# A change to a kernel

A Trainium2 kernel in raw Bass. Each change is traced through the code before it is run; then its result is given, and at the end why.

## The inputs

From the reference program:

~~~python
D_MODEL = 1024
BATCH = 1
SEQ = 512
DEPTH = 2
GRID_W = 64
CTX_LEN = 256
HEAD_DIM = 64
RET_HEADS = 4
RET_W = RET_HEADS * HEAD_DIM
ATT_Q_HEADS = 8
ATT_KV_HEADS = 2
ATT_GROUP = ATT_Q_HEADS // ATT_KV_HEADS
ATT_W = ATT_Q_HEADS * HEAD_DIM
KV_W = ATT_KV_HEADS * HEAD_DIM
CM_GROUPS = 4
CM_CH = 64
CM_W = CM_GROUPS * CM_CH
MIX_W = RET_W + ATT_W + CM_W
IN_SPLITS = (RET_W, RET_W, RET_W, RET_W, ATT_W, KV_W, KV_W, CM_W, CM_W)
IN_W = 4 * RET_W + ATT_W + 2 * KV_W + 2 * CM_W
CHUNK = 128
WINDOW = 128
BLOCK = 128
FFN_HID = -(-8 * D_MODEL // (3 * 256)) * 256
ROPE_BASE = 10000.0
AX_PAIRS = HEAD_DIM // 4
EPS = 1e-6
kernel_name = 'hymba_style_retention_swa_gmlp_dit_trunk'
F32 = jnp.float32
_drawn_inputs = setup_inputs
def setup_inputs(seed: int = 0) -> dict:
    key = jax.random.key(seed)
    ks = jax.random.split(key, 22)
    nrm = lambda k, shape, s: jax.random.normal(k, shape, F32) * s
    base_logit = jnp.log(jnp.exp2(5.0 + jnp.arange(RET_HEADS, dtype=F32)) - 1.0)
    return {
        'x': nrm(ks[0], (BATCH, SEQ, D_MODEL), 1.0),
        'c': nrm(ks[1], (BATCH, D_MODEL), 1.0),
        'ctx': nrm(ks[2], (BATCH, CTX_LEN, D_MODEL), 1.0),
        'c_ctx': nrm(ks[3], (D_MODEL,), 1.0),
        'w_mod': nrm(ks[4], (DEPTH, D_MODEL, 6 * D_MODEL), 0.5 * D_MODEL ** -0.5),
        'b_mod': nrm(ks[5], (DEPTH, 6 * D_MODEL), 0.02),
        'norm1_g': 1.0 + nrm(ks[6], (DEPTH, D_MODEL), 0.02),
        'norm2_g': 1.0 + nrm(ks[7], (DEPTH, D_MODEL), 0.02),
        'w_in': nrm(ks[8], (DEPTH, D_MODEL, IN_W), D_MODEL ** -0.5),
        'ret_decay_f': base_logit + nrm(ks[9], (DEPTH, RET_HEADS), 0.1),
        'ret_decay_b': base_logit + nrm(ks[10], (DEPTH, RET_HEADS), 0.1),
        'ret_norm_g': 1.0 + nrm(ks[11], (DEPTH, RET_W), 0.02),
        'attn_sink': nrm(ks[12], (DEPTH, ATT_Q_HEADS), 0.5),
        'cm_norm_g': 1.0 + nrm(ks[13], (DEPTH, CM_W), 0.02),
        'cm_w_s': nrm(ks[14], (DEPTH, CM_GROUPS, CHUNK, CHUNK), CHUNK ** -0.5),
        'cm_b_s': 1.0 + nrm(ks[15], (DEPTH, CM_GROUPS, CHUNK), 0.1),
        'w_out': nrm(ks[16], (DEPTH, MIX_W, D_MODEL), MIX_W ** -0.5),
        'w_gate': nrm(ks[17], (DEPTH, D_MODEL, FFN_HID), D_MODEL ** -0.5),
        'w_up': nrm(ks[18], (DEPTH, D_MODEL, FFN_HID), D_MODEL ** -0.5),
        'w_down': nrm(ks[19], (DEPTH, FFN_HID, D_MODEL), FFN_HID ** -0.5),
        'final_norm_g': 1.0 + nrm(ks[20], (D_MODEL,), 0.02),
    }
def setup_inputs(seed=0):
    import zlib
    import numpy as np
    out = dict(_drawn_inputs(seed))
    spreads = {}
    factors = {'norm1_g': 6.922,
     'norm2_g': 6.584,
     'ret_norm_g': 8.0,
     'attn_sink': 8.0,
     'cm_norm_g': 8.0,
     'cm_b_s': 3.667,
     'final_norm_g': 2.953}
    for name, (base, spread) in spreads.items():
        noise = np.random.default_rng([zlib.crc32(name.encode()), seed]).standard_normal(out[name].shape)
        drawn = base * np.exp(spread * noise) if base else spread * noise
        out[name] = __import__('jax').numpy.asarray(drawn.astype(out[name].dtype))
    for name, factor in factors.items():
        out[name] = (out[name] * factor).astype(out[name].dtype)
    return out
~~~

## The kernel

This version passes the check below. Parts that the changes do not touch are left out, as marked.

~~~python
from contextlib import ExitStack
import concourse.bass as bass
from concourse import mybir
F32 = mybir.dt.float32
F32R = mybir.dt.float32r
ALU = mybir.AluOpType
ACT = mybir.ActivationFunctionType
AX_X = mybir.AxisListType.X
P = 128
D = 1024
KC = D // P
DEPTH = 2
SX = 512
SC = 256
NT = SX + SC
# ... lines 16 to 18 left out
FFN = 2816
FSTEPS = FFN // 256
# ... lines 21 to 23 left out
PANELS = ["rv", "rk", "akav", "rq", "cv", "cu", "aq0", "aq1", "rg"]
PANEL_COL = {"rv": C_RV, "rk": C_RK, "akav": C_AK, "rq": C_RQ, "cv": C_CV, "cu": C_CU, "rg": C_RG}
NP_IN = len(PANELS)
# ... lines 27 to 34 left out
        self.eng, self.sem, self.n, self.shift = eng, sem, 0, 0
# ... lines 36 to 45 left out
def trunk(nc, x, c, ctx_in, c_ctx, w_mod, b_mod, norm1_g, norm2_g, w_in, ret_decay_f, ret_decay_b, ret_norm_g,
          attn_sink, cm_norm_g, cm_w_s, cm_b_s, w_out, w_gate, w_up, w_down, final_norm_g, consts, out):
    stack = ExitStack()
    with stack:
# ... lines 50 to 52 left out
        def sem(name):
            if name not in sems:
                sems[name] = stack.enter_context(nc.semaphore(name))
            return sems[name]
# ... lines 57 to 63 left out
        K = sb("consts_sb", [P, K_ALL])
# ... lines 65 to 67 left out
        raw = [sb(f"raw{i}", [P, 2048]) for i in range(2)]
        wh = [sb(f"wh{i}", [P, 2, 1024], F32R) for i in range(2)]
        wl = [sb(f"wl{i}", [P, 2, 1024], F32R) for i in range(2)]
# ... lines 71 to 75 left out
        modrow = sb("modrow", [4, 512])
# ... lines 77 to 86 left out
        sel = K[0:4, K_SEL:K_SEL + 2]
# ... lines 88 to 121 left out
        ps = stack.enter_context(nc.psum_tensor("ps", [P, 8, 512], F32))
# ... lines 123 to 130 left out
        A_IN = [0, NP_IN + 4 + FSTEPS]
        A_OUT = [a + NP_IN for a in A_IN]
        A_GATE = [a + 4 for a in A_OUT]
        N_MODB = 2 * NP_IN
        B_UP = [N_MODB, N_MODB + FSTEPS]
        J_IN, J_FFN = 4, 4 + NP_IN
        block = stack.enter_context(nc.Block())
        @block.sync
        def _(sp):
            def startup_panel(q):
                dst = [raw[0], raw[1], raw_s][q % 3]
                J, half = q // 2, q % 2
                sp.dma_start(dst[:, :].rearrange("p (j n) -> p j n", j=4),
                             mod_v[0][:, 4 * half:4 * half + 4, 512 * J:512 * J + 512]).then_inc(sem(f"st_ld{q % 3}"), 16)
            sp.dma_start(crow[:, 0, :], c[0].rearrange("(p j) -> p j", j=KC)).then_inc(sem("ld_c"), 16)
            sp.dma_start(crow[:, 1, :], c_ctx.rearrange("(p j) -> p j", j=KC)).then_inc(sem("ld_c"), 16)
            sp.dma_start(K[:, :], consts).then_inc(sem("ld_k"), 16)
            sp.dma_start(xin[:, 0:4, :], x[0].rearrange("(t p) d -> p t d", p=P)).then_inc(sem("ld_x"), 16)
            for q in range(3):
                startup_panel(q)
            sp.dma_start(xin[:, 4:6, :], ctx_in[0].rearrange("(t p) d -> p t d", p=P)).then_inc(sem("ld_ctx"), 16)
            rows = 0
            for v, n in ((norm1_g.rearrange("l (k p) -> (l k) p", p=P), 16), (norm2_g.rearrange("l (k p) -> (l k) p", p=P), 16),
                         (final_norm_g.rearrange("(k p) -> k p", p=P), 8), (ret_norm_g.rearrange("l (k p) -> (l k) p", p=P), 4),
                         (cm_norm_g.rearrange("l (k p) -> (l k) p", p=P), 4)):
                sp.dma_start(rows_a[rows:rows + n, :], v).then_inc(sem("ld_small"), 16)
                rows += n
            sp.dma_start(rows_b[:, :], b_mod.rearrange("l (k p) -> (l k) p", p=P)).then_inc(sem("ld_small"), 16)
            sp.dma_start(dec[:, 0:8], ret_decay_f.rearrange("l h -> (l h)").partition_broadcast(P)).then_inc(sem("ld_small"), 16)
            sp.dma_start(dec[:, 8:16], ret_decay_b.rearrange("l h -> (l h)").partition_broadcast(P)).then_inc(sem("ld_small"), 16)
            sp.dma_start(sinkb[:, :], attn_sink.rearrange("l h -> (l h)").partition_broadcast(P)).then_inc(sem("ld_small"), 16)
            sp.dma_start(cws[:, :, :], cm_w_s.rearrange("l g p q -> p (l g) q")).then_inc(sem("ld_small"), 16)
            for l in range(DEPTH):
                for g in range(4):
                    sp.dma_start(bsb[64 * (g % 2):64 * (g % 2) + 64, l, g // 2, :],
                                 cm_b_s[l, g].partition_broadcast(64)).then_inc(sem("ld_small"), 16)
            for q in range(3, 8):
                sp.wait_ge(sem("st_hi"), q - 2)
                sp.wait_ge(sem("st_lo"), q - 2)
                startup_panel(q)
            def a_free(a, first=False):
# ... lines 172 to 179 stand in the diff
                name = PANELS[p]
                if name.startswith("aq"):
                    for h in range(2):
                        q = 2 * int(name[2]) + h
                        for part in range(2):
                            col = C_AQ + HD * (q + 4 * part)
                            at = P * h + HD * part
                            sp.dma_start(dst[:, :, at:at + HD], win_v[l][:, :, col:col + HD]).then_inc(sem(f"ld_in{l}"), 16)
                else:
                    sp.dma_start(dst, win_v[l][:, :, PANEL_COL[name]:PANEL_COL[name] + 256]).then_inc(sem(f"ld_in{l}"), 16)
            def load_modb(b):
                b_free(b, first=(b == 0))
                J, half = J_IN + b // 2, b % 2
                l, Jl = J // 12, J % 12
                sp.dma_start(raw[1][:, :].rearrange("p (j n) -> p j n", j=4),
                             mod_v[l][:, 4 * half:4 * half + 4, 512 * Jl:512 * Jl + 512]).then_inc(sem("ld_modb"), 16)
            def load_out(l, p):
                a_free(A_OUT[l] + p)
                dst = raw[0][:, :].rearrange("p (k n) -> p k n", k=KC)
                cols = slice(256 * p, 256 * p + 256)
                sp.dma_start(dst[:, 0:2, :], wout_v[l][:, 0:2, cols]).then_inc(sem(f"ld_out{l}"), 16)
                for part in range(2):
                    rows = w_out[l, 256 + 256 * part:512 + 256 * part, cols].rearrange("(k p) n -> p k n", p=HD)
                    sp.dma_start(dst[64 * part:64 * part + 64, 2:6, :], rows).then_inc(sem(f"ld_out{l}"), 16)
                sp.dma_start(dst[:, 6:8, :], wout_v[l][:, 6:8, cols]).then_inc(sem(f"ld_out{l}"), 16)
            def load_ffn(l, s):
# ... lines 206 to 212 stand in the diff
                if not first:
                    sp.wait_ge(sem(f"hiD{l}"), 2 * s)
                    sp.wait_ge(sem(f"loD{l}"), 2 * s)
                sp.dma_start(raw_d[:, :].rearrange("p (k n) -> p k n", k=2),
                             down_v[l][:, bass.ds(2 * s, 2), :]).then_inc(sem(f"ld_down{l}"), 16)
            def load_modm(s, half, first=False):
                if not first:
                    sp.wait_ge(sem("hiM"), 4 * s + 2 * half)
                    sp.wait_ge(sem("loM"), 4 * s + 2 * half)
                sp.dma_start(raw_m[:, :].rearrange("p (j n) -> p j n", j=4),
                             mod_v[1][:, 4 * half:4 * half + 4, bass.ds(512 * (s + 1), 512)]).then_inc(sem("ld_modm"), 16)
            load_in(0, 0)
            load_modb(0)
            for p in range(NP_IN):
                load_modb(2 * p + 1)
                if p + 1 < NP_IN:
                    load_in(0, p + 1)
                    load_modb(2 * p + 2)
            for l in range(DEPTH):
                if l:
                    for p in range(NP_IN):
# ... lines 234 to 237 left out
                sp.wait_ge(sem("use_a"), 2 * A_GATE[l])
# ... lines 239 to 242 left out
                with sp.Fori(1, FSTEPS) as s:
# ... lines 244 to 248 left out
            for t in range(4):
                sp.wait_ge(sem("fin_evac"), 2 * t + 2)
                sp.dma_start(out[0, P * t:P * t + P, :], otok[:, t, :]).then_inc(sem("stored"), 16)
            sp.wait_ge(sem("stored"), 64)
        @block.gpsimd
        def _(pool):
            def lo(dst, src, hi, done):
                nc.gpsimd.tensor_tensor(dst, src, hi.bitcast(F32), ALU.subtract).then_inc(sem(done), 1)
            def raw_half(buf, h):
                return buf[:, :].rearrange("p (k j n) -> p j k n", k=KC, j=2)[:, h]
            def slot_half(t, h):
                return t[:, h, :].rearrange("p (k n) -> p k n", k=KC)
            def lo_a(a, h):
                pool.wait_ge(sem("hiA"), 2 * a + h + 1)
                lo(slot_half(wl[0], h), raw_half(raw[0], h), slot_half(wh[0], h), "loA")
# ... lines 264 to 272 stand in the diff
            def lo_down(l, s):
                for h in range(2):
                    pool.wait_ge(sem(f"hiD{l}"), 2 * s + h + 1)
# ... lines 276 to 294 stand in the diff
                        lo_a(a, 0)
                        lo_a(a, 1)
                with pool.Fori(A_OUT[l] + 1, A_GATE[l] + 1) as a:
                    lo_a(a, 0)
                    lo_a(a, 1)
                lo_b(B_UP[l], 0)
                lo_b(B_UP[l], 1)
                if l == 0:
                    lo_modm(0, 0)
                    lo_modm(1, 1)
                def ffn_step(s, first=False, last=False):
                    if not first:
                        lo_down(l, s - 1)
                    for h in range(2):
                        if not (last and l):
                            lo_a(A_GATE[l] + s + 1, h)
                        if not last:
                            lo_b(B_UP[l] + s + 1, h)
# ... lines 313 to 316 left out
                with pool.Fori(1, FSTEPS - 1) as s:
                    ffn_step(s)
                ffn_step(FSTEPS - 1, last=True)
                lo_down(l, FSTEPS - 1)
        @block.scalar
        def _(act):
            ch = Chain(act, sem("act_chain"))
            def copy(dst, src):
                return nc.scalar.activation(dst, src, ACT.Copy)
# ... lines 326 to 329 left out
            def hi_a(a, h, loaded, value, first=False):
# ... lines 331 to 335 left out
                copy(slot_half(wh[0], h), raw_half(raw[0], h)).then_inc(sem("hiA"), 1)
            def hi_modb(b, h, first=False):
# ... lines 338 to 342 left out
                copy(wh[1][:, h, :], raw[1][:, 1024 * h:1024 * h + 1024]).then_inc(sem("hiB"), 1)
            def hi_b(l, s, h):
                act.wait_ge(sem(f"ld_up{l}"), 16 * (s + 1))
                act.wait_ge(sem("use_b"), 2 * (B_UP[l] + s) + h - 1)
                copy(slot_half(wh[1], h), raw_half(raw[1], h)).then_inc(sem("hiB"), 1)
# ... lines 348 to 352 left out
            def hi_down(l, s, first=False):
# ... lines 354 to 356 left out
                elif l:
                    act.wait_ge(sem("dn1_mm0"), KC * FSTEPS)
# ... lines 359 to 363 left out
            for q in range(3):
                act.wait_ge(sem(f"st_ld{q}"), 16)
                copy([wh[0], wh[1], wh_s][q][:, :, :].rearrange("p h n -> p (h n)"),
                     [raw[0], raw[1], raw_s][q][:, :]).then_inc(sem("st_hi"), 1)
            for k in range(KC):
                act.wait_ge(sem("xt_mm"), k + 1)
                copy(xT[:, k, 0:SX], ps[:, k % 2, :])
                copy(xT[:, k, SX:NT], ps[:, 2 + k % 2, 0:SC]).then_inc(sem("xt_evac"), 1)
# ... lines 372 to 374 left out
            for q in range(3, 8):
                act.wait_ge(sem(f"st_ld{q % 3}"), 16 * (q // 3 + 1))
                act.wait_ge(sem("st_use"), q - 2)
                copy([wh[0], wh[1], wh_s][q % 3][:, :, :].rearrange("p h n -> p (h n)"),
                     [raw[0], raw[1], raw_s][q % 3][:, :]).then_inc(sem("st_hi"), 1)
# ... lines 380 to 396 left out
            for l in range(DEPTH):
# ... lines 398 to 409 left out
                for p, name in enumerate(PANELS):
                    for h in range(2):
                        n = 2 * p + h
                        act.wait_ge(sem("use_a"), 2 * (a0 + p) + h + 1)
                        if p + 1 < NP_IN:
# ... lines 415 to 418 left out
                        px, pc = ps[:, h, :], ps[:, 2 + h, 0:SC]
# ... lines 420 to 439 left out
                        if l == 0 and h == 1 and p + 1 < NP_IN:
                            hi_modb(2 * p + 2, 0)
                            hi_modb(2 * p + 2, 1)
                    if p == NP_CTX - 1:
                        for v in range(3):
                            act.wait_ge(sem(f"vtr_mm{l}"), v + 1)
                            cols = slice(P * v, P * v + P)
                            copy(vtok[:, 4:6, cols], ps[:, 7, 0:SC].rearrange("p (t n) -> p t n", t=2))
                            copy(vtok[:, 0:4, cols], ps[:, 5 + v % 2, :].rearrange("p (t n) -> p t n", t=4)).then_inc(sem(f"vtr_ev{l}"), 1)
                for v in range(2):
                    act.wait_ge(sem(f"vtr_mm{l}"), 4 + v)
                    cols = slice(P * v, P * v + P)
                    if l == 0:
                        copy(cvt[:, 4:6, cols], ps[:, 7, 0:SC].rearrange("p (t n) -> p t n", t=2))
# ... lines 454 to 463 left out
                for h in range(4):
# ... lines 465 to 472 left out
                    if h % 2:
                        r = h // 2
                        act.wait_ge(sem(f"ret_pv{l}"), (r + 1) * (16 if l == 0 else 12))
                        if l == 0:
                            copy(osb[:, r, SX:NT], ps[:, 6, 0:SC])
# ... lines 478 to 488 left out
                def softmax(u):
                    i, kv = units[u]
                    wd = len(local(i)) * P + SC
# ... lines 492 to 530 left out
                def chunk(s, h, par):
                    n = 2 * s + h
                    act.wait_ge(sem("use_b"), 2 * (B_UP[l] + s) + h + 1)
                    act.wait_ge(sem(f"ev_h{l}"), n + 1)
                    nc.scalar.activation(gs[:, 0:SX], ps[:, 3 * h, :], ACT.Silu).then_inc(sem(f"gs_rdy{l}"), 1)
                    if l == 0:
                        nc.scalar.activation(gs[:, SX:NT], ps[:, 3 * h + 2, 0:SC], ACT.Silu).then_inc(sem(f"gs_rdy{l}"), 1)
                    return n
                def chunk_hi(s, h, par):
                    n = 2 * s + h
                    act.wait_ge(sem(f"ev_h{l}"), n + 2)
                    copy(hh[:, par, h, 0:W], hf[:, 0:W]).then_inc(sem(f"hh_rdy{l}"), 1)
                def ffn_step(s, par, first=False, last=False, first_down=False):
                    if not first:
                        hi_down(l, s - 1, first=first_down)
                    for h in range(2):
# ... lines 547 to 550 left out
                        elif l == 0:
# ... lines 552 to 559 left out
                with act.Fori(0, 4) as i:
                    ffn_step(2 * i + 2, 0)
                    ffn_step(2 * i + 3, 1)
                ffn_step(FSTEPS - 1, 0, last=True)
                hi_down(l, FSTEPS - 1)
            norm(4, SX)
            for t in range(4):
                for half in range(2):
                    g = 2 * t + half
                    act.wait_ge(sem("fin_mm"), g + 1)
                    copy(otok[:, t, 512 * half:512 * half + 512], ps[:, 2 + g % 2, :]).then_inc(sem("fin_evac"), 1)
        @block.vector
        def _(dve):
            ch = Chain(dve, sem("dve_chain"))
            V = nc.vector
# ... lines 575 to 586 stand in the diff
            V.tensor_tensor(c4j[:, :, 2:4], csil[:, :, :], c4j[:, :, 0:2].bitcast(F32), ALU.subtract).then_inc(sem("c4_rdy"), 1)
            def lo_start(q):
                dve.wait_ge(sem("st_hi"), q + 1)
                wl_q, wh_q, raw_q = [(wl[0], wh[0], raw[0]), (wl[1], wh[1], raw[1]), (wl_s, wh_s, raw_s)][q % 3]
                V.tensor_tensor(wl_q[:, :, :].rearrange("p h n -> p (h n)"), raw_q[:, :],
                                wh_q[:, :, :].rearrange("p h n -> p (h n)").bitcast(F32), ALU.subtract).then_inc(sem("st_lo"), 1)
            for q in range(3):
                lo_start(q)
            dve.wait_ge(sem("vc_mm"), 1)
            V.tensor_copy(vcol[:, :], ps[:, 7, 0:N_ROWS + N_BROWS]).then_inc(sem("vc_evac"), 1)
            for q in range(3, 8):
                lo_start(q)
                if q % 2 == 1:
                    if q > 3:
                        mod_add(q // 2 - 2)
# ... lines 602 to 612 left out
            ch.link(V.tensor_scalar(lt1[:, :], lt2[:, :], 2.0, None, ALU.add))
# ... lines 614 to 616 left out
            ch.link(V.tensor_scalar(lt1[:, :], lt3[:, :], 1.0 / 15, 1.0 / 13, ALU.mult, ALU.add))
            for m in (11, 9, 7, 5, 3, 1):
                ch.link(V.tensor_tensor(lt1[:, :], lt1[:, :], lt3[:, :], ALU.mult))
                ch.link(V.tensor_scalar(lt1[:, :], lt1[:, :], 1.0 / m, None, ALU.add))
# ... lines 621 to 623 left out
            ch.link(V.tensor_tensor(lg[:, :], lt3[:, :], lt1[:, :], ALU.subtract))
            ch.link(V.tensor_scalar(nlg[:, :], lg[:, :], -1.0, None, ALU.mult))
            ch.link(V.tensor_scalar(blg[:, 0:8], lg[:, 0:8], float(SX), None, ALU.mult))
            ch.link(V.tensor_scalar(blg[:, 8:16], lg[:, 8:16], float(SC), None, ALU.mult))
            def norm(u, W):
                l, second = u // 2, u % 2
                pt = [(0, SX, 0)] + ([(SX, NT, 1)] if W == NT else [])
                if u < 4:
# ... lines 632 to 634 left out
                    ch.link(V.scalar_tensor_tensor(acol[:, :, :], modcol[:, 48 * l + KC * v:48 * l + KC * v + KC, :], 1.0,
                                                   gb, ALU.add, ALU.mult))
                for k in range(KC):
                    dve.wait_ge(sem("nsq_rdy"), 8 * u + k + 1)
                    if k:
                        ins = V.tensor_tensor(nacc[:, 0:W], nacc[:, 0:W], nsq[:, k % 2, 0:W], ALU.add)
# ... lines 641 to 645 left out
                for c0, c1, s in pt:
                    last = V.tensor_scalar(nrb[:, c0:c1], ps[:, s, 0:c1 - c0], 1.0 / D, EPS, ALU.mult, ALU.add)
# ... lines 648 to 656 left out
                def lo(k):
                    dve.wait_ge(sem("zh_rdy"), 8 * u + k + 1)
                    V.tensor_tensor(zl[:, k, 0:W], nxz[:, k % 2, 0:W], zh[:, k, 0:W].bitcast(F32), ALU.subtract
                                    ).then_inc(sem("z_rdy"), 1)
                for k in range(KC):
                    if k >= 2:
                        dve.wait_ge(sem("z_rdy"), 8 * u + k - 1)
                    ch.link(V.tensor_tensor(nxz[:, k % 2, 0:W], xT[:, k, 0:W], nrb[:, 0:W], ALU.mult))
                    for c0, c1, s in pt:
                        last = V.tensor_scalar(nxz[:, k % 2, c0:c1], nxz[:, k % 2, c0:c1], acol[:, k, s:s + 1],
                                               modcol[:, sh + k, s:s + 1], ALU.mult, ALU.add)
                    last.then_inc(sem("nzf_rdy"), 1)
                    if k:
                        lo(k - 1)
                lo(KC - 1)
# ... lines 672 to 677 stand in the diff
                        if name in ("rk", "rq", "aq0", "aq1") or (name == "akav" and h == 0):
                            dst = {"rk": rk[:, h], "rq": rq[:, h], "akav": ak, "aq0": aq[:, h], "aq1": aq[:, 2 + h]}[name]
                            dve.wait_ge(sem(f"ev_in{l}"), 2 * p + h + 1)
                            src = rtmp[:, rope_n % 2, :]
                            ch.then(V.stream_shuffle(shuf[:, :], src, [(j + 16) % 32 for j in range(32)]))
                            ch.link(V.tensor_tensor(dst[:, 0:SX], src, ropeC, ALU.mult))
                            ch.link(V.tensor_tensor(shuf[:, :], shuf[:, :], ropeS, ALU.mult))
# ... lines 685 to 690 stand in the diff
                        mod_copy("use_b", 4 * p + 4)
                if l == 0:
                    mod_add(J_IN + NP_IN - 1)
                nt = W // P
                G = 4 * nt
                dve.wait_ge(sem(f"vtr_ev{l}"), 5)
                cv = cvt[:, 0:nt, :].rearrange("p t (g d) -> p (t g) d", d=HD)
                sq = cmsq[:, 0:nt, :].rearrange("p t (g d) -> p (t g) d", d=HD)
                def wide(i):
                    return cmst[:, i, 0:G].unsqueeze(2).to_broadcast([P, G, HD])
                ch.link(V.tensor_reduce(cmst[:, 0, 0:G], cv, AX_X, ALU.add))
                ch.link(V.tensor_scalar(cmst[:, 0, 0:G], cmst[:, 0, 0:G], 1.0 / HD, None, ALU.mult))
                ch.link(V.tensor_tensor(cv, cv, wide(0), ALU.subtract))
                ch.link(V.tensor_tensor(sq, cv, cv, ALU.mult))
                ch.link(V.tensor_reduce(cmst[:, 1, 0:G], sq, AX_X, ALU.add))
                V.tensor_scalar(cmst[:, 1, 0:G], cmst[:, 1, 0:G], 1.0 / HD, EPS, ALU.mult, ALU.add).then_inc(sem("cm_var"), 1)
# ... lines 707 to 711 left out
                for c0, c1, s in parts(l == 0):
                    n = c1 - c0
                    for r in range(2):
                        src = ps[:, 5 + r, :] if s == 0 else ps[:, 7, SC * r:SC * r + SC]
# ... lines 716 to 718 left out
                        ch.link(V.scalar_tensor_tensor(dst.rearrange("p (t q) -> p t q", q=P),
                                                       src.rearrange("p (t q) -> p t q", q=P), g, bias, ALU.mult, ALU.add))
                        V.tensor_tensor(dst, dst, cu[:, r, c0:c1], ALU.mult).then_inc(sem(f"cm_f{l}"), 1)
                        dve.wait_ge(sem(f"cm_hi{l}"), e + 1)
                        V.tensor_tensor(zl[:, 6 + r, c0:c1], dst, zh[:, 6 + r, c0:c1].bitcast(F32), ALU.subtract
# ... lines 724 to 731 left out
                def table_end(h):
                    b = h % 2
                    dve.wait_ge(sem(f"T_exp{l}"), h + 1)
                    ch.link(V.tensor_tensor(T[:, b, 384:512], T[:, b, 384:512], eye, ALU.add))
                    V.tensor_tensor(TC[:, b, :], TC[:, b, :], TD[:, :], ALU.add).then_inc(sem(f"T_done{l}"), 1)
# ... lines 737 to 740 left out
                for h in range(4):
# ... lines 742 to 744 left out
                    for c, s in jobs:
                        n = (SX, SC)[s]
# ... lines 747 to 757 left out
                for r in range(2):
                    dve.wait_ge(sem(f"gmean_mm{l}"), r + 1)
                    for c0, c1, s in parts(l == 0):
                        last = V.tensor_tensor(oc[:, c0:c1], osb[:, r, c0:c1], ps[:, (7, 4)[s], 0:c1 - c0], ALU.subtract)
                    last.then_inc(sem(f"oc_rdy{l}"), 1)
                    dve.wait_ge(sem(f"gvar_mm{l}"), r + 1)
                    for c0, c1, s in parts(l == 0):
                        last = V.tensor_scalar(gsq[:, c0:c1], ps[:, (7, 4)[s], 0:c1 - c0], EPS, None, ALU.add)
# ... lines 766 to 773 left out
                    V.tensor_tensor(zl[:, r, 0:W], oc[:, 0:W], zh[:, r, 0:W].bitcast(F32), ALU.subtract
# ... lines 775 to 780 left out
                def scores(u):
                    i, kv = units[u]
                    nl = P * len(local(i))
                    wd = nl + SC
# ... lines 785 to 787 left out
                    for c in range(4):
# ... lines 789 to 791 left out
                        V.tensor_tensor_reduce(s_at[:, u % 2, c, 0:wd], pair[:, SX - nl:SX + SC], K[:, mask:mask + wd], SCALE,
                                               sinkb[:, 8 * l + hd:8 * l + hd + 1], ALU.add, ALU.max,
# ... lines 794 to 796 left out
                    V.tensor_tensor(stats[:, u % 2, 8:12], sinkb[:, 8 * l + 4 * kv:8 * l + 4 * kv + 4], stats[:, u % 2, 4:8],
                                    ALU.add).then_inc(sem(f"at_nb{l}"), 1)
                def weights(u):
                    i, kv = units[u]
                    wd = P * len(local(i)) + SC
                    dve.wait_ge(sem(f"at_exp{l}"), u + 1)
                    ch.link(V.tensor_tensor(stats[:, u % 2, 16:20], stats[:, u % 2, 16:20], stats[:, u % 2, 12:16], ALU.add))
# ... lines 804 to 808 left out
                def rest(u):
                    i, kv = units[u]
                    if kv:
                        dve.wait_ge(sem(f"at_hi{l}"), u // 2 + 1)
                        q = slice(P * i, P * i + P)
                        V.tensor_tensor(zl[:, 2:6, q], ps[:, 7, :].rearrange("p (c q) -> p c q", c=4),
                                        zh[:, 2:6, q].bitcast(F32), ALU.subtract).then_inc(sem(f"at_lo{l}"), 1)
# ... lines 816 to 821 left out
                for p in range(4):
                    for h in range(2):
                        n = 2 * p + h
                        dve.wait_ge(sem("use_a"), 2 * (A_OUT[l] + p) + h + 1)
                        for c0, c1, s in parts(l == 0):
                            last = V.scalar_tensor_tensor(xT[:, n, c0:c1], ps[:, h + 2 * s, 0:c1 - c0],
                                                          modcol[:, 48 * l + 16 + n, s:s + 1], xT[:, n, c0:c1], ALU.mult, ALU.add)
# ... lines 829 to 832 left out
                V.memset(stats[:, 0, 1:2], 0.0).then_inc(sem(f"ev_h{l}"), 1)
                V.memset(stats[:, 0, 2:3], 0.0).then_inc(sem(f"ev_d{l}"), 1)
                def chunk(s, h, par):
                    n = 2 * s + h
                    per = 2 if l == 0 else 1
                    for c0, c1, sc in parts(l == 0):
                        dve.wait_ge(sem(f"gs_rdy{l}"), per * n + sc + 1)
                        up = ps[:, 3 * h + 1, :] if sc == 0 else ps[:, 3 * h + 2, SC:2 * SC]
                        last = V.tensor_tensor(hf[:, c0:c1], gs[:, c0:c1], up, ALU.mult)
                    last.then_inc(sem(f"ev_h{l}"), 1)
                    dve.wait_ge(sem(f"hh_rdy{l}"), n + 1)
                    V.tensor_tensor(hl[:, par, h, 0:W], hf[:, 0:W], hh[:, par, h, 0:W].bitcast(F32), ALU.subtract
                                    ).then_inc(sem(f"h_rdy{l}"), 1)
                    dve.wait_ge(sem(f"h_rdy{l}"), n + 1)
                def down(s):
                    dve.wait_ge(sem(f"ev_d{l}"), KC * s + 1)
# ... lines 849 to 862 stand in the diff
                        mod_copy("use_m", 4 * s + 4)
                    chunk(s, 1, par)
                    if l == 0:
                        mod_add(J_FFN + s)
                    if not first:
                        down(s - 1)
                ffn_step(0, 0, first=True)
                ffn_step(1, 1)
                with dve.Fori(0, 4) as i:
                    ffn_step(2 * i + 2, 0)
                    ffn_step(2 * i + 3, 1)
                ffn_step(FSTEPS - 1, 0)
                down(FSTEPS - 1)
                dve.wait_ge(sem(f"ev_d{l}"), KC * FSTEPS + 1)
# ... lines 877 to 888 stand in the diff
                    for w in (w_hi, w_lo):
                        last = MM(ps[:, MODBANK[0], :], c4[:, 4 * j:4 * j + P], w[:, 512 * jj:512 * jj + 512],
                                  start=(j == 0 and w is w_hi), stop=(j == 7 and w is w_lo))
                return last
# ... lines 893 to 899 stand in the diff
            pe.wait_ge(sem("ld_ctx"), 16)
            for k in range(KC):
                if k >= 2:
                    pe.wait_ge(sem("xt_evac"), k - 1)
                for t in range(6):
                    dst = ps[:, k % 2, P * t:P * t + P] if t < 4 else ps[:, 2 + k % 2, P * (t - 4):P * (t - 4) + P]
                    last = TR(dst, xin[:, t, P * k:P * k + P], eye)
                last.then_inc(sem("xt_mm"), 1)
            pe.wait_ge(sem("ld_small"), 16 * 18)
            TR(ps[:, 7, 0:N_ROWS], rows_a[:, :], eye[0:N_ROWS, 0:N_ROWS])
            TR(ps[:, 7, N_ROWS:N_ROWS + N_BROWS], rows_b[:, :], eye[0:N_BROWS, 0:N_BROWS]).then_inc(sem("vc_mm"), 1)
            for i in range(8):
                last = TR(ps[:, 5 + i // 4, P * (i % 4):P * (i % 4) + P], cws[:, i, :], eye)
            last.then_inc(sem("ws_mm"), 1)
            pe.wait_ge(sem("c4_rdy"), 1)
            pe.wait_ge(sem("vc_evac"), 1)
            for q in range(8):
                J = q // 2
                pe.wait_ge(sem("st_lo"), q + 1)
                wh_q, wl_q = [(wh[0], wl[0]), (wh[1], wl[1]), (wh_s, wl_s)][q % 3]
                if q % 2 == 0 and J:
                    mod_finish(J - 1)
                for hh_ in range(2):
                    last = mod_half(2 * (q % 2) + hh_, wh_q[:, hh_, :], wl_q[:, hh_, :])
                last.then_inc(sem("st_use"), 1)
            mod_finish(3)
            def norm(u, W):
                pe.wait_ge(sem("nacc_rdy"), 8 * u + 8)
                for c0, c1, s in ([(0, SX, 0)] + ([(SX, NT, 1)] if W == NT else [])):
                    last = MM(ps[:, s, 0:c1 - c0], ones, nacc[:, c0:c1], start=True, stop=True)
# ... lines 930 to 932 left out
            def panel_half(a, h, ctx):
                pe.wait_ge(sem("loA"), 2 * a + h + 1)
                for c0, c1, s in parts(ctx):
                    for k in range(KC):
                        w = slice(P * k, P * k + P)
                        dst = ps[:, h + 2 * s, 0:c1 - c0]
                        MM(dst, wh[0][:, h, w], zh[:, k, c0:c1], start=(k == 0), stop=False)
                        MM(dst, wh[0][:, h, w], zl[:, k, c0:c1], start=False, stop=False)
                        last = MM(dst, wl[0][:, h, w], zh[:, k, c0:c1], start=False, stop=(k == KC - 1))
                last.then_inc(sem("use_a"), 1)
            for l in range(DEPTH):
                W = NT if l == 0 else SX
                norm(2 * l, NT)
                def in_step(p, ctx, first=False):
                    for h in range(2):
                        if not first:
                            pe.wait_ge(sem(f"ev_in{l}"), 2 * p + h - 1)
                        panel_half(A_IN[l] + p, h, ctx)
                        if l == 0:
                            if h == 0 and not first:
# ... lines 953 to 959 stand in the diff
                with pe.Fori(1, NP_CTX) as p:
                    in_step(p, True)
                def to_tokens(v, slot, ctx, order):
                    pe.wait_ge(sem(f"ev_in{l}"), order)
                    if v:
                        pe.wait_ge(sem(f"vtr_ev{l}"), v)
                    if l == 0:
                        pe.wait_ge(sem("modcol_rdy"), J_IN + (NP_CTX - 1 if v < 3 else NP_IN))
                    for t in range(6 if ctx else 4):
                        dst = ps[:, 5 + (v % 3) % 2, P * t:P * t + P] if t < 4 else ps[:, 7, P * (t - 4):P * (t - 4) + P]
                        last = TR(dst, vT[:, slot, P * t:P * t + P], eye)
                    last.then_inc(sem(f"vtr_mm{l}"), 1)
                for v in range(3):
                    to_tokens(v, v, True, 6)
                pe.wait_ge(sem(f"vtr_ev{l}"), 3)
                with pe.Fori(NP_CTX, NP_IN) as p:
                    in_step(p, l == 0)
                if l == 0:
                    mod_finish(J_IN + NP_IN - 1)
# ... lines 979 to 981 left out
                for s in range(2 if l == 0 else 1):
                    for r in range(2):
                        for t in range((4, 2)[s]):
                            for g2 in range(2):
                                cols = (0, SC * r)[s] + P * t
                                last = MM(ps[64 * g2:64 * g2 + 64, (5 + r, 7)[s], cols:cols + P],
# ... lines 988 to 994 left out
                def score(j):
# ... lines 996 to 1000 left out
                    MM(ps[:, j % 3, 0:q.stop - q.start], rk[b:b + 64, r, P * c:P * c + P], rq[b:b + 64, r, q],
                       start=True, stop=True).then_inc(sem(f"ret_sc{l}"), 1)
                def value(j):
                    h, c, s = jobs[j]
                    b = 64 * (h % 2)
                    n = (SX, SC)[s]
# ... lines 1007 to 1010 left out
                    last = MM(ps[b:b + 64, 5 + s, 0:n], vtok[:, c, HD * h:HD * h + HD], Pm[:, j % 3, 0:n],
# ... lines 1012 to 1019 left out
                for r in range(2):
# ... lines 1021 to 1023 left out
                    for c0, c1, s in parts(l == 0):
                        last = MM(ps[:, (7, 4)[s], 0:c1 - c0], blk, osb[:, r, c0:c1], start=True, stop=True)
                    last.then_inc(sem(f"gmean_mm{l}"), 1)
                    pe.wait_ge(sem(f"gsq_rdy{l}"), r + 1)
                    for c0, c1, s in parts(l == 0):
                        last = MM(ps[:, (7, 4)[s], 0:c1 - c0], blk, gsq[:, c0:c1], start=True, stop=True)
# ... lines 1030 to 1035 left out
                def scores(u):
# ... lines 1037 to 1040 left out
                    for c in range(4):
# ... lines 1042 to 1044 left out
                        if loc:
                            MM(ps[:, 2 * (c % 2), SX - nl:SX], q, ak[b:b + 64, P * loc[0]:P * loc[0] + nl], start=True, stop=True)
                        MM(ps[:, 2 * (c % 2) + 1, 0:SC], q, ak[b:b + 64, SX:NT], start=True, stop=True).then_inc(sem(f"at_sc{l}"), 1)
                g = 0
                def values(u):
# ... lines 1050 to 1063 left out
                    for kk, tile in enumerate(chunks):
                        pe.wait_ge(sem(f"at_pt{l}"), g0 + kk + 1)
                        last = MM(ps[64 * kv:64 * kv + 64, 7, :], vtok[:, tile, 256 + HD * kv:256 + HD * kv + HD], pT[:, kk, :],
                                  start=(kk == 0), stop=(kk == len(chunks) - 1))
                    last.then_inc(sem(f"at_o{l}"), 1)
                for u in range(len(units)):
                    scores(u)
                    if u:
                        values(u - 1)
                values(len(units) - 1)
                pe.wait_ge(sem(f"at_lo{l}"), len(blocks))
                def out_step(p, first=False):
                    for h in range(2):
                        if not first:
                            pe.wait_ge(sem(f"ev_out{l}"), 2 * p + h - 1)
                        panel_half(A_OUT[l] + p, h, l == 0)
                out_step(0, first=True)
# ... lines 1081 to 1087 stand in the diff
                        for k in range(KC):
                            w = slice(P * k, P * k + P)
                            MM(dst, wt_h[:, h, w], zh[:, k, c0:c1], start=(k == 0), stop=False)
                            MM(dst, wt_h[:, h, w], zl[:, k, c0:c1], start=False, stop=False)
                            last = MM(dst, wt_l[:, h, w], zh[:, k, c0:c1], start=False, stop=(k == KC - 1))
                    return last
                def ffn_mod(s, h):
                    for hh_ in range(2):
                        pe.wait_ge(sem("loM"), 4 * s + 2 * h + hh_ + 1)
                        last = mod_half(2 * h + hh_, wh_m[:, hh_, :], wl_m[:, hh_, :])
                        last.then_inc(sem("use_m"), 1)
# ... lines 1099 to 1112 stand in the diff
                                last = MM(dst, wl_d[:, k, w], hh[:, par, k, c0:c1], start=False, stop=(k == 1))
# ... lines 1114 to 1119 stand in the diff
                        last = up_gate(wh[0], wl[0], h, (ps[:, 3 * h, :], ps[:, 3 * h + 2, 0:SC]))
# ... lines 1121 to 1136 stand in the diff
                ffn_step(1, 1)
                with pe.Fori(0, 4) as i:
# ... lines 1139 to 1148 stand in the diff
                for half in range(2):
                    g = 2 * t + half
                    if g >= 2:
                        pe.wait_ge(sem("fin_evac"), g - 1)
                    for i in range(4):
                        last = TR(ps[:, 2 + g % 2, P * i:P * i + P], fz[:, 4 * half + i, P * t:P * t + P], eye)
                    last.then_inc(sem("fin_mm"), 1)
_INS = ['x', 'c', 'ctx', 'c_ctx', 'w_mod', 'b_mod', 'norm1_g', 'norm2_g', 'w_in', 'ret_decay_f', 'ret_decay_b',
        'ret_norm_g', 'attn_sink', 'cm_norm_g', 'cm_w_s', 'cm_b_s', 'w_out', 'w_gate', 'w_up', 'w_down', 'final_norm_g']
def shape_constants():
    import numpy as np
    k = np.zeros((P, K_ALL), np.float32)
    k[:, K_EYE:K_EYE + P] = np.eye(P)
    k[:, K_ONES:K_ONES + P] = 1.0
    for g in range(2):
# ... lines 1164 to 1196 left out
~~~

## The check

Each version is built for the chip and then run in the instruction-level simulator with its race detector on. The run must end, and the outputs must be finite and agree with the reference within bounds. A version can fail by a data race, a semaphore race, a deadlock, NaN or inf, wrong values, a read of memory that it has not written, or a refusal by the build. The simulator fills memory that was never written with NaN and refuses most reads of bytes that still belong to an earlier tile.

## Change 1, to the kernel above

~~~diff
--- before.py
+++ after.py
@@ -172,8 +172,12 @@
                 sp.wait_ge(sem("st_hi" if first else "hiA"), 7 if first else 2 * a)
                 sp.wait_ge(sem("st_lo" if first else "loA"), 7 if first else 2 * a)
             def b_free(b, first=False):
-                sp.wait_ge(sem("st_hi" if first else "hiB"), 8 if first else 2 * b)
-                sp.wait_ge(sem("st_lo" if first else "loB"), 8 if first else 2 * b)
+                if first:
+                    sp.wait_ge(sem("st_hi"), 8)
+                    sp.wait_ge(sem("st_lo"), 8)
+                else:
+                    sp.wait_ge(sem("hiB"), 2 * b)
+                    sp.wait_ge(sem("lo_modb"), 2 * b)
             def load_in(l, p):
                 a_free(A_IN[l] + p, first=(l == 0 and p == 0))
                 dst = raw[0][:, :].rearrange("p (k n) -> p k n", k=KC)
@@ -206,7 +210,11 @@
                 a_free(A_GATE[l] + s)
                 sp.dma_start(raw[0][:, :].rearrange("p (k n) -> p k n", k=KC),
                              gate_v[l][:, :, bass.ds(256 * s, 256)]).then_inc(sem(f"ld_gate{l}"), 16)
-                b_free(B_UP[l] + s)
+                up = FSTEPS * l + s
+                if type(up) is int and up == 0:
+                    sp.wait_ge(sem("lo_modb"), 2 * N_MODB)
+                else:
+                    sp.wait_ge(sem("loB"), 2 * up)
                 sp.dma_start(raw[1][:, :].rearrange("p (k n) -> p k n", k=KC),
                              up_v[l][:, :, bass.ds(256 * s, 256)]).then_inc(sem(f"ld_up{l}"), 16)
             def load_down(l, s, first=False):
@@ -264,9 +272,6 @@
             def lo_b(b, h):
                 pool.wait_ge(sem("hiB"), 2 * b + h + 1)
                 lo(slot_half(wl[1], h), raw_half(raw[1], h), slot_half(wh[1], h), "loB")
-            def lo_modb(b, h):
-                pool.wait_ge(sem("hiB"), 2 * b + h + 1)
-                lo(wl[1][:, h, :], raw[1][:, 1024 * h:1024 * h + 1024], wh[1][:, h, :], "loB")
             def lo_modm(m, h):
                 pool.wait_ge(sem("hiM"), m + 1)
                 lo(wl_m[:, h, :], raw_m[:, 1024 * h:1024 * h + 1024], wh_m[:, h, :], "loM")
@@ -276,19 +281,9 @@
                     lo(wl_d[:, h, :], raw_d[:, 1024 * h:1024 * h + 1024], wh_d[:, h, :], f"loD{l}")
             lo_a(0, 0)
             lo_a(0, 1)
-            lo_modb(0, 0)
-            lo_modb(0, 1)
-            with pool.Fori(0, NP_IN - 1) as p:
-                lo_a(p + 1, 0)
-                lo_modb(2 * p + 1, 0)
-                lo_modb(2 * p + 1, 1)
-                lo_a(p + 1, 1)
-                lo_modb(2 * p + 2, 0)
-                lo_modb(2 * p + 2, 1)
-            lo_a(NP_IN, 0)
-            lo_modb(N_MODB - 1, 0)
-            lo_modb(N_MODB - 1, 1)
-            lo_a(NP_IN, 1)
+            with pool.Fori(1, NP_IN + 1) as a:
+                lo_a(a, 0)
+                lo_a(a, 1)
             for l in range(DEPTH):
                 if l:
                     with pool.Fori(A_IN[l] + 1, A_OUT[l] + 1) as a:
@@ -575,12 +570,12 @@
             def mod_copy(*done):
                 dve.wait_ge(sem(done[0]), done[1])
                 V.tensor_copy(modrow[:, :], ps[0:4, MODBANK[0], :]).then_inc(sem("modrow_rdy"), 1)
-            MODBANK = [4]
+            MODBANK, MODCOLS = [4], [7]
             def mod_add(J):
                 dve.wait_ge(sem("mod_fin"), J + 1)
                 b = vcol[:, bass.ds(N_ROWS + 4 * J, 4)].unsqueeze(2).to_broadcast([P, 4, 2])
                 V.tensor_tensor(modcol[:, bass.ds(4 * J, 4), :],
-                                ps[:, 7, 256:264].rearrange("p (i s) -> p i s", i=4), b, ALU.add).then_inc(sem("modcol_rdy"), 1)
+                                ps[:, MODCOLS[0], 256:264].rearrange("p (i s) -> p i s", i=4), b, ALU.add).then_inc(sem("modcol_rdy"), 1)
             ch.link(V.memset(c4[:, :].bitcast(F32), 0.0))
             dve.wait_ge(sem("csil_rdy"), 1)
             ch.link(V.tensor_copy(c4j[:, :, 0:2], csil[:, :, :]))
@@ -672,6 +667,13 @@
             for l in range(DEPTH):
                 W = NT if l == 0 else SX
                 norm(2 * l, NT)
+                def lo_modb(b):
+                    for h in range(2):
+                        dve.wait_ge(sem("hiB"), 2 * b + h + 1)
+                        V.tensor_tensor(wl[1][:, h, :], raw[1][:, 1024 * h:1024 * h + 1024], wh[1][:, h, :].bitcast(F32),
+                                        ALU.subtract).then_inc(sem("lo_modb"), 1)
+                if l == 0:
+                    lo_modb(0)
                 rope_n = 0
                 for p, name in enumerate(PANELS):
                     for h in range(2):
@@ -685,6 +687,8 @@
                             V.tensor_tensor(dst[:, 0:SX], dst[:, 0:SX], shuf[:, :], ALU.add).then_inc(sem(f"rope_done{l}"), 1)
                             rope_n += 1
                             dve.wait_ge(sem(f"rope_done{l}"), rope_n)
+                        if l == 0 and 2 * p + h + 1 < N_MODB:
+                            lo_modb(2 * p + h + 1)
                         if l == 0 and h == 0 and p:
                             mod_add(J_IN + p - 1)
                     if l == 0:
@@ -849,14 +853,14 @@
                     for n in range(KC):
                         for c0, c1, sc in parts(l == 0):
                             dve.wait_ge(sem(f"dn{sc}_mm{l}"), KC * s + n + 1)
-                            src = ps[:, 6, :] if sc == 0 else ps[:, 7, SC * (n % 2):SC * (n % 2) + SC]
+                            src = ps[:, (0, 6)[n % 2], :] if sc == 0 else ps[:, (2, 7)[n % 2], 0:SC]
                             last = V.scalar_tensor_tensor(xT[:, n, c0:c1], src, modcol[:, 48 * l + 40 + n, sc:sc + 1],
                                                           xT[:, n, c0:c1], ALU.mult, ALU.add)
                             if sc == 0:
                                 last.then_inc(sem(f"ev_d{l}"), 1)
                             else:
                                 last.then_inc(sem(f"ev_dc{l}"), 1)
-                MODBANK[0] = 6
+                MODBANK[0], MODCOLS[0] = 6, 1
                 def ffn_step(s, par, first=False):
                     chunk(s, 0, par)
                     if l == 0:
@@ -877,12 +881,12 @@
                 if l == 0:
                     dve.wait_ge(sem("ev_dc0"), KC * FSTEPS)
                 V.memset(stats[:, 0, 0:1], 0.0).then_inc(sem("x_done"), 1)
-                MODBANK[0] = 4
+                MODBANK[0], MODCOLS[0] = 4, 7
             norm(4, SX)
         @block.tensor
         def _(pe):
             MM, TR = nc.tensor.matmul, nc.tensor.transpose
-            MODBANK = [4]
+            MODBANK, MODCOLS = [4], [7]
             def mod_half(m, w_hi, w_lo):
                 for jj in range(2):
                     j = 2 * m + jj
@@ -893,7 +897,7 @@
             def mod_finish(J):
                 pe.wait_ge(sem("modrow_rdy"), J + 1)
                 for i in range(4):
-                    last = MM(ps[:, 7, 256 + 2 * i:258 + 2 * i], modrow[0:4, P * i:P * i + P], sel, start=True, stop=True)
+                    last = MM(ps[:, MODCOLS[0], 256 + 2 * i:258 + 2 * i], modrow[0:4, P * i:P * i + P], sel, start=True, stop=True)
                 last.then_inc(sem("mod_fin"), 1)
             pe.wait_ge(sem("ld_k"), 16)
             pe.wait_ge(sem("ld_x"), 16)
@@ -953,7 +957,7 @@
                                 mod_finish(J_IN + p - 1)
                             b = 2 * p + h
                             for hh_ in range(2):
-                                pe.wait_ge(sem("loB"), 2 * b + hh_ + 1)
+                                pe.wait_ge(sem("lo_modb"), 2 * b + hh_ + 1)
                                 last = mod_half(2 * h + hh_, wh[1][:, hh_, :], wl[1][:, hh_, :])
                                 last.then_inc(sem("use_b"), 1)
                 in_step(0, True, first=True)
@@ -1081,7 +1085,7 @@
                 with pe.Fori(1, 4) as p:
                     out_step(p)
                 norm(2 * l + 1, W)
-                MODBANK[0] = 6
+                MODBANK[0], MODCOLS[0] = 6, 1
                 def up_gate(wt_h, wt_l, h, banks):
                     for c0, c1, s in parts(l == 0):
                         dst = banks[s]
@@ -1099,14 +1103,15 @@
                 def down(s, par):
                     pe.wait_ge(sem(f"loD{l}"), 2 * s + 2)
                     pe.wait_ge(sem(f"h_rdy{l}"), 2 * s + 2)
+                    start = type(s) is int and s == 0
                     for n in range(KC):
                         w = slice(P * n, P * n + P)
                         for c0, c1, sc in parts(l == 0):
-                            if sc == 0:
-                                pe.wait_ge(sem(f"ev_d{l}"), KC * s + n + 1)
-                            elif n:
-                                pe.wait_ge(sem(f"ev_dc{l}"), KC * s + n)
-                            dst = ps[:, 6, :] if sc == 0 else ps[:, 7, SC * (n % 2):SC * (n % 2) + SC]
+                            if sc == 0 and not (start and n == 0):
+                                pe.wait_ge(sem(f"ev_d{l}"), KC * s + n)
+                            if sc == 1 and not (start and n < 2):
+                                pe.wait_ge(sem(f"ev_dc{l}"), KC * s + n - 1)
+                            dst = ps[:, (0, 6)[n % 2], :] if sc == 0 else ps[:, (2, 7)[n % 2], 0:SC]
                             for k in range(2):
                                 MM(dst, wh_d[:, k, w], hh[:, par, k, c0:c1], start=(k == 0), stop=False)
                                 MM(dst, wh_d[:, k, w], hl[:, par, k, c0:c1], start=False, stop=False)
@@ -1114,6 +1119,10 @@
                             last.then_inc(sem(f"dn{sc}_mm{l}"), 1)
                 def ffn_step(s, par, first=False):
                     a, b = A_GATE[l] + s, B_UP[l] + s
+                    if not (type(s) is int and s < 2):
+                        pe.wait_ge(sem(f"ev_d{l}"), KC * (s - 1))
+                        if l == 0:
+                            pe.wait_ge(sem("ev_dc0"), KC * (s - 1) - 1)
                     for h in range(2):
                         pe.wait_ge(sem("loA"), 2 * a + h + 1)
                         pe.wait_ge(sem(f"ev_h{l}"), 2 * s + h) if not first else None
@@ -1121,16 +1130,18 @@
                         last.then_inc(sem("use_a"), 1)
                         if l == 0 and h:
                             ffn_mod(s, 1)
-                        pe.wait_ge(sem("loB"), 2 * b + h + 1)
+                        pe.wait_ge(sem("loB"), 2 * (b - N_MODB) + h + 1)
+                        if l == 0 and h == 0 and not first:
+                            pe.wait_ge(sem("modcol_rdy"), J_FFN + s)
                         last = up_gate(wh[1], wl[1], h, (ps[:, 3 * h + 1, :], ps[:, 3 * h + 2, SC:2 * SC]))
                         last.then_inc(sem("use_b"), 1)
                         if l == 0 and h == 0:
                             if not first:
                                 pe.wait_ge(sem("ev_d0"), KC * (s - 1) + 1)
                             ffn_mod(s, 0)
+                    pe.wait_ge(sem(f"ev_h{l}"), 2 * s + 2)
                     if l == 0:
                         mod_finish(J_FFN + s)
-                        pe.wait_ge(sem("modcol_rdy"), J_FFN + s + 1)
                     if not first:
                         down(s - 1, 1 - par)
                 ffn_step(0, 0, first=True)
@@ -1139,10 +1150,8 @@
                     ffn_step(2 * i + 2, 0)
                     ffn_step(2 * i + 3, 1)
                 ffn_step(FSTEPS - 1, 0)
-                if l == 0:
-                    pe.wait_ge(sem("ev_dc0"), KC * (FSTEPS - 1))
                 down(FSTEPS - 1, 0)
-                MODBANK[0] = 4
+                MODBANK[0], MODCOLS[0] = 4, 7
             norm(4, SX)
             pe.wait_ge(sem("fz_rdy"), 8)
             for t in range(4):
~~~

### Trace

1. The hunks, in order:
- `b_free` splits: SP now waits `lo_modb` in place of `loB`.
- `load_ffn`: the raw[1] wait becomes `lo_modb` ≥ 2·N_MODB for the first up panel, else `loB` ≥ 2·up.
- Pool loses `lo_modb` (wl[1], `loB`), and its first loops become Fori(1, NP_IN+1) of `lo_a`.
- DVE `mod_add` reads bank MODCOLS.
- DVE gains `lo_modb(b)` on wl[1] and semaphore `lo_modb`, called before and inside the panel loop.
- DVE `down` reads banks 0/6, with context in 2/7.
- MODCOLS is 1 during the FFN and 7 elsewhere, on DVE and PE.
- PE `in_step` waits `lo_modb`.
- PE `down`, `ffn_step` and the tail get new banks and waits.

2. Totals of the split counters. N_MODB = 18 and B_UP = [18, 29]. `hiB` still counts both kinds of panel, so pool's `lo_b(18, 0)` still waits `hiB` ≥ 37. `loB` now starts at zero with up panels: PE waits 2·(b−18)+h+1, which is 1 at l=0, s=0 and 23 at l=1, s=0 (b=29). Pool has produced 22 after eleven panels, so 23 is the first of layer 1. The totals agree.

3. Can raw[1] be overwritten early, now that the up load no longer waits `hiB`? For s=0, `lo_modb` ≥ 36 means DVE finished b=17, and each DVE subtract follows `hiB` ≥ 2b+h+1, so ACT's read precedes it. For s=5, `loB` ≥ 10 follows pool's own `hiB` wait. At l=1, s=0, up = 11 and the wait is 22. The dropped wait is implied.

4. Call counts of the new DVE routine. `lo_modb(0)` precedes the loop; (p=0,h=0) gives b=1, (0,1) gives 2, (4,0) gives 9, (8,0) gives 17, and (8,1) gives 18, which is not < 18. That is 18 panels of two increments, 36. Pool covers a=0, then 1..9 by Fori(1, 10), then 10..13: no gap and no repeat.

5. Do wl[1] writes meet PE reads or another writer? DVE's last startup write to wl[1] is q=7, and PE waits for it by `st_lo` ≥ 8. `hi_modb`'s waits are in lines left out; they are unchanged, and the removed pool code relied on the same `hiB`. The handover to pool is printed: `hi_b` for s=0 waits `use_b` ≥ 35 and 36, PE's last uses of each half at b=17, and these follow `lo_modb`. Pool's write then follows `hiB` 37 or 38. The subtract has the same form as `lo_start`: SBUF fp32 and F32R, both inputs from partition 0, legal on DVE.

6. Could DVE block in `lo_modb` while ACT or PE needs it? Take p=2. `lo_modb(4)` was done at (1,1), before `mod_copy` of p=1. PE at (2,0) runs its panel, then `mod_finish(J_IN+1)` on that copy, then b=4. DVE at (2,0) waits `ev_in` for rope, then `hiB` for b=5, which needs only PE's use of b=4 and a load gated by `lo_modb` ≥ 10, already reached. Then `mod_add(J_IN+1)` gives `modcol_rdy` J_IN+2, the value `to_tokens` needs with NP_CTX = 3 (`order` 6 halves). `lo_modb(6)` at (2,1) needs ACT's `hi_modb(6)`, printed before ACT's `vtr_mm` wait; that in turn needs PE's b=5, whose low part DVE made at (2,0).
For p=0, SP's `load_modb(1)` waits b=0, after DVE's norm, and `load_in(0, 1)` sits behind it; neither is needed by that norm. At p=8, b=17 goes out before `mod_copy` waits `use_b` 36. The exact place of `hi_modb(2p+1)` is left out, but any place within ACT's p iteration keeps this order acyclic.

7. FFN: is bank 0 or 2 drained before `down` writes it? Bank 0 holds the h=0 gate; bank 2 holds gate and up context. PE waits `ev_h` ≥ 2s+2. The opening memset counts 1, so this means chunk 2s (h=0) is finished; DVE's product follows ACT's Silu by `gs_rdy` and itself reads bank 2's upper half. `mod_finish` into bank 1 follows the same wait, so the h=0 up read of bank 1 is over.

8. Inside `down`, n reuses the bank of n−2. `ev_d` after item j (0-based over all steps) is j+2. For s'=1, n=0 the wait is 8, so item 6 is drained, the last on bank 0. For n=1, 9 means item 7, bank 6. `ev_dc` has no opening count in the printed lines, and the final wait KC·FSTEPS agrees; n=1 waits 8, item 7; n=2 waits 9, item 8, bank 2. For s'=0 the skipped waits (n=0; context n<2) are first uses of the pair after step 7's fence, and n=2 waits `ev_d` 2 and `ev_dc` 1, both item 0.

9. Going back to gate matmuls: at s=2, PE waits `ev_d` ≥ 8 and `ev_dc0` ≥ 7, both item 6 of `down(0)`, the last on banks 0 and 2. At s=10 the waits are 72 and 71, item 70, n=6 of `down(8)`. s<2 has no earlier `down` before its gates. `down(10)` n=0 waits 80, item 78, n=6 of `down(9)`.

10. Bank 6 is also MODBANK. `ffn_mod(s, 0)` waits `ev_d0` ≥ 8(s−1)+1, all of `down(s-2)`, item n=7 included. `down(s-1)` n=1 overwrites bank 6 after `mod_finish`, which waited `modrow_rdy`, so the row has been copied. Bank 7 now carries only odd context items during the FFN.

11. PE no longer waits `modcol_rdy` J_FFN+s+1 before `down`. That guarded the old bank 7 sharing; `mod_add` now reads bank 1, while `down` writes 0, 2, 6, 7. The next write to bank 1 is up h=0 of step s+1, and PE waits `modcol_rdy` ≥ J_FFN+(s+1), which is `mod_add(J_FFN+s)`. `modrow` is not rewritten early either: DVE's `mod_add` has waited `mod_fin` before the next `mod_copy`.

12. Does the new fence close a cycle? DVE runs chunk(s,0), `mod_copy`, chunk(s,1), `mod_add`, `down(s-1)`. PE's `ev_h` wait needs the first and `mod_finish` the second; `use_m` 4s+4 comes from PE's earlier `ffn_mod(s, 1)`. `down(s-1)` n=2 needs DVE to pass `mod_add`, whose `mod_fin` PE has already issued. No cycle.

13. `start=True` clears bits for a whole bank on the 32-partition quadrants that the matmul writes, as the Trainium skill states for PSUM. No group stays open in banks 0, 1, 2 or 7 when another starts, and bank 6's mod group is closed and copied before n=1. At the layer's end DVE waits every `ev_d` and `ev_dc0` before `x_done`; MODCOLS returns to 7 on both engines.

14. Forecast: no fault is established. The riskiest access is `down` n=0 writing banks 0 and 2 that the gate shares; `pe.wait_ge(sem(f"ev_h{l}"), 2 * s + 2)` closes it one way and the `KC * (s - 1)` waits the other. What remains uncertain is only ACT's unprinted `hi_modb` lines. The version should pass.

Verdict before the run: it passes the check (chance of passing: 88 in 100).

### Result

The version passed the check.

## Why change 1 passed

A near version failed with a data race:

~~~text
PsumBankConflict: PSUM bank conflict (core 0): PE WRITE(ps) and the earlier DVE READ(ps) both use PSUM bank 1, partitions 0-31, and nothing orders them: the earlier instruction is DVE instruction #533 and engine PE is only synchronized with DVE instructions through #529.
Prior Instruction I-3128 : DVE TensorTensor wait:S[mod_fin]>=14 out=[dt.float32@modcol_set+104:[[192, 128], [1, 8]]] in=[dt.float32@ps_set+768:[[4096, 128], [1, 8]], dt.float32@vcol_set+100:[[144, 128], [1, 4], [0, 2]]] op=AluOpType.add  update:S[modcol_rdy]++1
[cut]
~~~

From that version to this one:

~~~diff
--- before.py
+++ after.py
@@ -1132,4 +1132,6 @@
                             ffn_mod(s, 1)
                         pe.wait_ge(sem("loB"), 2 * (b - N_MODB) + h + 1)
+                        if l == 0 and h == 0 and not first:
+                            pe.wait_ge(sem("modcol_rdy"), J_FFN + s)
                         last = up_gate(wh[1], wl[1], h, (ps[:, 3 * h + 1, :], ps[:, 3 * h + 2, SC:2 * SC]))
                         last.then_inc(sem("use_b"), 1)
~~~

The most exposed place is PSUM bank 1. With `MODCOLS[0]` set to 1, `mod_finish` writes its columns 256 to 263 and DVE's `mod_add` reads them, while `up_gate` for h=0 writes the same bank through `ps[:, 3 * h + 1, :]`. The change also removes the old `modcol_rdy` wait after `mod_finish`.

The near version lacks only the added `pe.wait_ge(sem("modcol_rdy"), J_FFN + s)`. Its message shows that gap: the DVE read waits `mod_fin` >= 14, so J is 13 = J_FFN and s is 0. The offset 768 is 512 + 256, which is bank 1, column 256. The PE writer is cut from the message; by PE order it is likely the h=0 up matmul of step 1.

At s=1 the only DVE count that PE waits for before that matmul is `ev_h` >= 2, met by the opening memset and chunk(0,0). `mod_add(13)` comes after chunk(0,1), so nothing orders it. The added wait is for 14, exactly its increment. From s=2 the entry wait on `ev_d` >= KC·(s−1) also follows `mod_add` of step s−1 in DVE order, so the printed lines leave s=1 as the exposed trip.

The rule is the Trainium skill's on PSUM: two engines must not access one bank and quadrant at once. Message and page agree.

On a chip. No chip run of this version is shown, and a pass in the simulator leaves that open.

The trace in hindsight. The forecast was right. Step 11 decided it: it pairs the removed wait with the bank 1 read and the new `modcol_rdy` value, which is `mod_add(J_FFN+s)`.

Step 11 is false in one trip: "The next write to bank 1 is up h=0 of step s+1". At s=10 there is no step 11; the next printed PE write to bank 1 is layer 1's `norm(2 * l, NT)`, behind `nacc_rdy`, whose increment is left out.

The other counts recount correctly. Steps 5 and 6 rest on the unprinted waits of `hi_modb`, and step 6 infers NP_CTX = 3 from `order` 6. Step 6 also claims too much with "any place within ACT's p iteration": SP's load of panel 2p+2 waits `hiB` through panel 2p+1, so `hi_modb(2p+1)` must come before the printed `hi_modb(2 * p + 2, 0)`. The pass settles these doubts for the simulator only.

To carry over. When a small result moves into a PSUM bank that another engine's matmuls refill, and an old wait is dropped, check that the refill waits for the last reader, above all in the first trips that skip steady-state waits.
